# A change to a kernel

A Trainium2 kernel in Tile. Each change is traced through the code before it is run; then its result is given, and at the end why.

## The inputs

From the reference program:

~~~python
D_MODEL = 1024
BATCH = 1
SEQ = 2048
DEPTH = 1
DEC_BATCH = 8
DEC_SEQ = 8
PAST_LEN = 4096
PAGE_SIZE = 128
HEAD_DIM = 64
D_ATTN = D_MODEL // 2
D_RWKV = D_MODEL - D_ATTN
N_HEADS = D_ATTN // HEAD_DIM
N_KV_HEADS = 2
GQA_GROUP = N_HEADS // N_KV_HEADS
D_KV = N_KV_HEADS * HEAD_DIM
WINDOW = 128
BLOCK = 128
ROPE_THETA = 10000.0
RWKV_HEADS = D_RWKV // HEAD_DIM
D_DECAY_LORA = 32
D_A_LORA = 32
D_GATE_LORA = 96
D_SHIFT = 3 * D_RWKV + D_DECAY_LORA + D_A_LORA + D_GATE_LORA
D_IN = D_ATTN + 2 * D_KV + D_SHIFT
D_FF = 2816
CONV_W = 3
RMS_EPS = 1e-6
GN_EPS = 64e-5
NEG_INF = -1e30
kernel_name = "hymba_swa_sink_rwkv7_convffn_step"
_drawn_inputs = setup_inputs
def setup_inputs(seed: int = 0) -> dict:
    key = jax.random.key(seed)
    ks = jax.random.split(key, 32)
    nrm = lambda i, shape, s: jax.random.normal(ks[i], shape, jnp.float32) * s
    unif = lambda i, shape, lo, hi: jax.random.uniform(ks[i], shape, jnp.float32, lo, hi)
    L = DEPTH
    return {
        "x_prompt": nrm(0, (BATCH, SEQ, D_MODEL), 1.0),
        "x_sample": nrm(1, (DEC_BATCH, DEC_SEQ, D_MODEL), 1.0),
        "cache_k_win": nrm(2, (L, DEC_BATCH, WINDOW, N_KV_HEADS, HEAD_DIM), 1.0),
        "cache_v_win": nrm(3, (L, DEC_BATCH, WINDOW, N_KV_HEADS, HEAD_DIM), 1.0),
        "state_shift": nrm(4, (L, DEC_BATCH, D_SHIFT), 1.0),
        "state_wkv": nrm(5, (L, DEC_BATCH, RWKV_HEADS, HEAD_DIM, HEAD_DIM), 0.3),
        "state_conv": nrm(6, (L, DEC_BATCH, CONV_W - 1, D_FF), 1.0),
        "g_pre_mix": 1.0 + nrm(7, (L, D_MODEL), 0.05),
        "w_in": nrm(8, (L, D_MODEL, D_IN), D_MODEL ** -0.5),
        "attn_sinks": nrm(9, (L, N_HEADS), 0.5),
        "mu_shift": unif(10, (L, D_SHIFT), 0.0, 1.0),
        "w0": unif(11, (L, D_RWKV), -1.5, 1.5),
        "w_decay_up": nrm(12, (L, D_DECAY_LORA, D_RWKV), 0.1),
        "a0": nrm(13, (L, D_RWKV), 0.1),
        "w_a_up": nrm(14, (L, D_A_LORA, D_RWKV), 0.1),
        "w_g_up": nrm(15, (L, D_GATE_LORA, D_RWKV), D_GATE_LORA ** -0.5),
        "k_k": 0.85 + nrm(16, (L, D_RWKV), 0.05),
        "k_a": 1.0 + nrm(17, (L, D_RWKV), 0.05),
        "r_k": nrm(18, (L, RWKV_HEADS, HEAD_DIM), 0.1),
        "gn_w": 1.0 + nrm(19, (L, D_RWKV), 0.05),
        "gn_b": nrm(20, (L, D_RWKV), 0.01),
        "w_out": nrm(21, (L, D_MODEL, D_MODEL), D_MODEL ** -0.5),
        "g_post_mix": 1.0 + nrm(22, (L, D_MODEL), 0.05),
        "g_pre_ffn": 1.0 + nrm(23, (L, D_MODEL), 0.05),
        "w_ffn_in": nrm(24, (L, D_MODEL, 2 * D_FF), D_MODEL ** -0.5),
        "conv_w": nrm(25, (L, CONV_W, D_FF), CONV_W ** -0.5),
        "conv_b": nrm(26, (L, D_FF), 0.01),
        "w_ffn_out": nrm(27, (L, D_FF, D_MODEL), D_FF ** -0.5),
        "g_post_ffn": 1.0 + nrm(28, (L, D_MODEL), 0.05),
    }
def setup_inputs(seed=0):
    import zlib
    import numpy as np
    out = dict(_drawn_inputs(seed))
    spreads = {}
    factors = {'attn_sinks': 8.0, 'k_k': 4.585, 'gn_b': 7.68, 'conv_b': 8.0}
    for name, (base, spread) in spreads.items():
        noise = np.random.default_rng([zlib.crc32(name.encode()), seed]).standard_normal(out[name].shape)
        drawn = base * np.exp(spread * noise) if base else spread * noise
        out[name] = __import__('jax').numpy.asarray(drawn.astype(out[name].dtype))
    for name, factor in factors.items():
        out[name] = (out[name] * factor).astype(out[name].dtype)
    return out
~~~

## The kernel

This version passes the check below. Parts that the changes do not touch are left out, as marked.

~~~python
import math
from contextlib import ExitStack
import numpy as np
import concourse.bass as bass
import concourse.tile as tile
from concourse import mybir
F32 = mybir.dt.float32
F32R = mybir.dt.float32r
I32 = mybir.dt.int32
AF = mybir.ActivationFunctionType
ALU = mybir.AluOpType
AX = mybir.AxisListType
PSUM = bass.MemoryType.PSUM
DRAM = bass.MemoryType.DRAM
D = 1024
KT = 8
HD = 64
NH = 8
WIN = 128
DB = 8
DS = 8
NS = DB * DS
FF = 2816
NF = FF // 128
DSH = 1696
RMS_EPS = 1e-6
GN_EPS = 64e-5
T = 256
CH = 64
NC_ = T // CH
TW = T + NS
NB = T // 128
CDEC = math.exp(-0.5)
NEG = -1e30
UW, GW = 288, 512 + NS
XB, WB, XT = 10, 7, 3
V_MU, V_W0, V_A0, V_KK, V_KA, V_RK, V_GW, V_GB, V_GPRE = 0, 14, 18, 22, 26, 30, 34, 38, 42
NV = 50
def newton(v, out, src, scale, eps, tmp):
    x, t = tmp
    v.tensor_scalar(out=x, in0=src, scalar1=scale, scalar2=eps, op0=ALU.mult, op1=ALU.add)
    v.tensor_scalar(out=out.bitcast(I32), in0=x.bitcast(I32), scalar1=1, scalar2=None, op0=ALU.arith_shift_right)
    v.tensor_scalar(out=out.bitcast(I32), in0=out.bitcast(I32), scalar1=-1.0, scalar2=float(0x5F3759DF), op0=ALU.mult, op1=ALU.add)
    for _ in range(3):
        v.tensor_tensor(out=t, in0=out, in1=out, op=ALU.mult)
        v.scalar_tensor_tensor(out=t, in0=t, scalar=-0.5, in1=x, op0=ALU.mult, op1=ALU.mult)
        v.scalar_tensor_tensor(out=out, in0=t, scalar=1.5, in1=out, op0=ALU.add, op1=ALU.mult)
def rsqrt(nc, pool, out, src, scale, eps, n, p, tag="nr"):
    newton(nc.vector, out, src, scale, eps, [pool.tile([128, 8], F32, tag=tag, name=f"nr{i}", bufs=2)[:p, :n] for i in range(2)])
def units(n):
    m = (n + UW - 1) // UW
    return [(i * (n // m), n // m) for i in range(m)]
class Seg:
    BUFS = {"k": 4}
    SHARED = {"v", "bv", "e", "arbk"}
    def __init__(self, c0, n, nb, nl, cl, sfx, scanm, prev, nxt):
        self.c0, self.n, self.nb, self.nl, self.cl, self.sfx = c0, n, nb, nl, cl, sfx
        self.scanm, self.prev, self.next = scanm, prev, nxt
class Mixer:
    def __init__(self, tc, nc, a, seq, oT, pools):
        self.tc, self.nc, self.a, self.seq, self.oT = tc, nc, a, seq, oT
        self.cp, self.sp, self.pp, self.dp = pools
        self.ip = self.sp
        self.gps = ExitStack()
        self.gp = self.gps.enter_context(tc.tile_pool(name="gp", bufs=2))
        self.banks = {}
        self.k_prev = None
        self.v_prev = None
        self.consts()
    def t2(self, name, w=512, p=128, dt=F32, tag="t2", bufs=None):
        t = self.sp.tile([128, w], dt, tag=tag, name=name, **({"bufs": bufs} if bufs else {}))
        return t if p == 128 else t[:p]
    def b4(self, shape, name, tag):
        return self.sp.tile(shape, F32, tag=tag, name=name, bufs={"G": 4, "s": 2, "Gs": 1, "st": 4, "um": 1}[tag])
    def ps(self, name, tag="wk"):
        tag = self.banks.get(tag, tag)
        return self.pp.tile([128, 512], F32, tag=tag, name=name, bufs={"gm": 2, "in": 1, "at": 2, "wk": 2, "py": 1}[tag])
    def rsqrt(self, out, src, scale, eps, n, p=128, tag="nr"):
        rsqrt(self.nc, self.sp, out, src, scale, eps, n, p, tag)
    def consts(self):
        nc, cp, a = self.nc, self.cp, self.a
        for n, shape in (("vec", [128, NV]), ("ident", [128, 128]), ("ones", [128, 128])):
            t = cp.tile(shape, F32, name=n)
# ... lines 84 to 87 left out
        self.omu = cp.tile([128, 14], F32, name="omu")
        v.tensor_scalar(out=self.omu, in0=vec[:, V_MU:V_MU + 14], scalar1=-1.0, scalar2=1.0, op0=ALU.mult, op1=ALU.add)
        self.hw0 = cp.tile([128, 4], F32, name="hw0")
        v.tensor_scalar(out=self.hw0, in0=vec[:, V_W0:V_W0 + 4], scalar1=0.5, scalar2=None, op0=ALU.mult)
        self.ha0 = cp.tile([128, 4], F32, name="ha0")
        v.tensor_scalar(out=self.ha0, in0=vec[:, V_A0:V_A0 + 4], scalar1=0.5, scalar2=None, op0=ALU.mult)
        self.hka = cp.tile([128, 4], F32, name="hka")
        v.tensor_scalar(out=self.hka, in0=vec[:, V_KA:V_KA + 4], scalar1=0.5, scalar2=None, op0=ALU.mult)
        self.oka = cp.tile([128, 4], F32, name="oka")
        v.tensor_scalar(out=self.oka, in0=vec[:, V_KA:V_KA + 4], scalar1=-0.5, scalar2=1.0, op0=ALU.mult, op1=ALU.add)
        self.scanm = cp.tile([128, TW], F32, name="scanm")
# ... lines 99 to 101 left out
        self.carry = cp.tile([128, 14, 1], F32, name="carry")
        nc.gpsimd.memset(self.carry, 0.0)
        self.nshift = cp.tile([128, 14, 8], F32, name="nshift")
        nc.gpsimd.memset(self.nshift, 0.0)
        self.S = []
        for i in range(2):
            s = cp.tile([128, 4, 128], F32, name=f"S{i}")
# ... lines 109 to 111 left out
    def more_consts(self):
        nc, cp, a = self.nc, self.cp, self.a
        for n, shape in (("sel", [128, 32]), ("blockones", [128, 128]),
                         ("wkmask", [128, 128]), ("amask", [128, 256]), ("sink", [128, 8]), ("g_up", [96, 512]),
                         ("smask", [128, 128]), ("samask", [128, 160]), ("ssink", [128, 2]), ("sshift", [128, 14, 8])):
            t = cp.tile(shape, F32, name=n)
            nc.sync.dma_start(out=t, in_=a[n])
            setattr(self, n, t)
    def stacks(self):
        nc, cp, a = self.nc, self.cp, self.a
# ... lines 122 to 126 left out
        for j in range(2):
            w = cp.tile([96, 512], F32R, name=f"lw{j}")
# ... lines 129 to 135 left out
        self.sel2 = cp.tile([40, 512], F32R, name="sel2")
        self.d2 = cp.tile([40, TW], F32R, name="d2")
# ... lines 138 to 141 left out
    def stack(self, t, s, j):
        nc = self.nc
        x = self.sp.tile([96, s.n], F32R, tag=f"ls{j}" + s.sfx, name="ls", bufs=1)
        q, o = slice(32 * j, 32 * j + 32), slice(32 - 32 * j, 64 - 32 * j)
        nc.scalar.copy(out=x[q], in_=t[q])
        nc.vector.tensor_copy(out=x[64:96], in_=t[q])
        nc.vector.tensor_tensor(out=x[o], in0=t[q], in1=x[q].bitcast(F32), op=ALU.subtract)
        return x
    def vcol(self, base, i, p=128):
        return self.vec[:p, base + i:base + i + 1]
    def prep_x(self, t0, n, c0):
        nc, sp, a = self.nc, self.sp, self.a
        xhi, xlo = self.xhi, self.xlo
        nt = (n + 127) // 128
        ss = sp.tile([128, 4], F32, tag="ss", name="ss", bufs=2)
# ... lines 157 to 163 left out
        rs = sp.tile([128, 4], F32, tag="rs", name="rs", bufs=2)
        self.rsqrt(rs[:w, :nt], ss[:w, :nt], 1.0 / D, RMS_EPS, nt, w)
        pb = self.ps("rb_ps", "in")
        for i in range(nt):
            dg = sp.tile([128, 128], F32, tag="dg", name="dg", bufs=1)
            nc.vector.tensor_scalar(out=dg[:w, :w], in0=self.ident[:w, :w], scalar1=rs[:w, i:i + 1], scalar2=None, op0=ALU.mult)
            nc.tensor.matmul(pb[:, i * 128:i * 128 + w], self.ones[:w, :], dg[:w, :w], start=True, stop=True)
        rb = self.t2("rb", w=T, tag="rb", bufs=1)
        nc.scalar.copy(out=rb[:, :n], in_=pb[:, :n])
# ... lines 173 to 179 left out
    def gemm(self, src, m):
# ... lines 181 to 184 left out
        for k0 in (0, KT // 2):
            w = gp.tile([128, KT // 2, 128], F32, tag="w", name="w", bufs=3)
            nc.sync.dma_start(out=w[:, :, :m], in_=src[:, k0:k0 + KT // 2, :])
            wh = gp.tile([128, KT // 2, 128], F32R, tag="wh", name="wh", bufs=3)
            nc.scalar.copy(out=wh[:, :, :m], in_=w[:, :, :m])
            wl = gp.tile([128, KT // 2, 128], F32R, tag="wl", name="wl", bufs=3)
            nc.gpsimd.tensor_tensor(out=wl[:, :, :m], in0=w[:, :, :m], in1=wh[:, :, :m].bitcast(F32), op=ALU.subtract)
            halves.append((k0, wh, wl))
        ps = self.ps("gm", "gm")
# ... lines 194 to 201 left out
    def f(self, s, tag, name, bufs):
        own = s.sfx and tag not in Seg.SHARED
        return self.sp.tile([128, s.n], F32, tag=tag + s.sfx if own else tag, name=name + s.sfx, bufs=Seg.BUFS.get(tag, 1) if own else bufs)
    def shift(self, i, pss, tag, bufs):
        nc, sp = self.nc, self.sp
        outs = []
        m = pss[0].shape[0]
        for s, ps in zip(self.segs, pss):
            r3 = lambda t: t.rearrange("p (b l) -> p b l", l=s.nl)
            out = self.f(s, tag, tag, bufs)
            h = sp.tile([128, s.nb, s.nl + 1], F32, tag="h" + s.sfx, name="h", bufs=2)[:m]
# ... lines 213 to 221 left out
    def rwkv_inputs(self):
# ... lines 223 to 229 left out
        for s, t in zip(segs, sg):
# ... lines 231 to 233 left out
            s.EC = self.sp.tile([128, s.n // s.cl, 4], F32, tag="ec" + s.sfx, name="ec", bufs=2)
# ... lines 235 to 243 left out
        for s, ps in zip(segs, pss):
# ... lines 245 to 255 left out
    def pair_inputs(self, s, p, k, r, vt):
        nc, sp, v = self.nc, self.sp, self.nc.vector
# ... lines 258 to 269 left out
        e1 = sp.tile([128, n // s.cl, s.cl + 1], F32, tag="e1" + s.sfx, name="e1", bufs=2)
# ... lines 271 to 274 left out
        ar = sp.tile([128, n // 64, 128], F32, tag="arbk", name="ar", bufs=16)
        bk = sp.tile([128, n // 64, 128], F32, tag="arbk", name="bk", bufs=16)
# ... lines 277 to 296 left out
    def scores(self, G, ars, bks, mask):
        nc = self.nc
        pe, po = self.ps("sc_e"), self.ps("sc_o")
        for p in range(4):
            nc.tensor.matmul(pe[:, 128 * p:128 * p + 128], bks[p][0:64], ars[p][0:64], start=True, stop=True)
            nc.tensor.matmul(po[:, 128 * p:128 * p + 128], bks[p][64:128], ars[p][64:128], start=True, stop=True)
        m = mask.unsqueeze(1).to_broadcast([128, 4, 128])
        Gv = G.rearrange("p (q e) t -> p e q t", e=2)
        for i, ps in enumerate((pe, po)):
            nc.vector.tensor_tensor(out=Gv[:, i], in0=ps.rearrange("p (q t) -> p q t", t=128), in1=m, op=ALU.mult)
        return G
    def invert(self, Gs, steps):
        nc, sp, v = self.nc, self.sp, self.nc.vector
# ... lines 310 to 312 left out
        dg = self.dp.tile([128, 1024], F32, tag="dg", name="dgr")
# ... lines 314 to 319 left out
        gb = self.ip.tile([128, 32, 32], F32, tag="iv", name="gb", bufs=3)
        nc.sync.dma_start(out=gb[:nb], in_=dg[:nb, :].rearrange("q (s t) -> q s t", t=32))
        tt = self.ip.tile([128, 32, 32], F32, tag="iv", name="tt", bufs=3)
        tmp = self.ip.tile([128, 32, 32], F32, tag="iv", name="tmp", bufs=3)
# ... lines 324 to 336 left out
        nc.scalar.copy(out=xx[:nb], in_=tt[:nb].rearrange("q s t -> q t s"))
        dx = self.dp.tile([128, 1024], F32, tag="dx", name="dxr")
        nc.sync.dma_start(out=dx[:nb, :], in_=xx[:nb].rearrange("q s t -> q (s t)"))
        if full:
            dt = self.dp.tile([128, 1024], F32, tag="dt", name="dtr")
            nc.scalar.dma_start(out=dt[:nb, :], in_=tt[:nb].rearrange("q s t -> q (s t)"))
        for c, G in enumerate(Gs):
# ... lines 344 to 347 left out
            if full:
                zt = sp.tile([64, 256], F32, tag="zt", name="zt", bufs=2)
# ... lines 350 to 360 left out
    def bk_tok(self, bks, name):
        nc = self.nc
        ps = self.ps("bkt")
        for p in range(4):
            nc.tensor.transpose(ps[:, 128 * p:128 * p + 128], bks[p], self.ident)
        t = self.t2(name, tag="bkt", bufs=2)
        nc.scalar.copy(out=t, in_=ps)
        return t
# ... lines 369 to 384 left out
    def outputs(self, py, G, uv, state):
        nc = self.nc
        hq = [slice(64 * h, 64 * h + 64) for h in range(NH)]
        for p in range(4):
            for i, (l, r) in enumerate(state(p)):
                nc.tensor.matmul(py[:, 128 * p:128 * p + 128], l, r, start=p == 0 and i == 0, stop=False)
        for h in range(NH):
            nc.tensor.matmul(py[:, hq[h]], G[:, h, 64:128], uv[:, hq[h]], start=False, stop=h == NH - 1)
    def chain(self, s, Gs):
        nc, sp, v = self.nc, self.sp, self.nc.vector
        AR, BK, V, EC = s.AR, s.BK, s.V, s.EC
        hh = [slice(0, 64), slice(64, 128)]
# ... lines 397 to 400 left out
        for c in range(NC_):
# ... lines 402 to 415 left out
            se = sp.tile([128, 4, 64], F32, tag="se", name="se", bufs=1)
# ... lines 417 to 427 left out
                py = self.ps("py", "py")
# ... lines 429 to 432 left out
    def groupnorm(self, y, w=128):
        nc, sp, v = self.nc, self.sp, self.nc.vector
        y3 = y[:w].rearrange("q (h d) -> q h d", d=HD)
        st = sp.tile([128, 8], F32, tag="st", name="st", bufs=4)[:w]
# ... lines 437 to 441 left out
        var = sp.tile([128, 8], F32, tag="st", name="var", bufs=4)[:w]
        v.tensor_reduce(out=var, in_=sq.rearrange("q (h d) -> q h d", d=HD), op=ALU.add, axis=AX.X)
        rs = sp.tile([128, 8], F32, tag="st", name="rsg", bufs=4)[:w]
        self.rsqrt(rs, var, 1.0 / HD, GN_EPS, 8, w, "nrg")
        v.tensor_tensor(out=y3, in0=y3, in1=rs.unsqueeze(2).to_broadcast([w, 8, HD]), op=ALU.mult)
    def finish(self, ys, s, t0):
        nc, v = self.nc, self.nc.vector
        n, BV, sg = s.n, s.BV, s.sg
# ... lines 450 to 464 left out
    def qkv(self, g):
        nc, sp, a, v = self.nc, self.sp, self.a, self.nc.vector
        segs = self.segs
        for s in segs:
# ... lines 469 to 472 left out
            s.q = sp.tile([128, 4, s.n], F32, tag="q" + s.sfx, name="q", bufs=1)
# ... lines 474 to 485 left out
        for s, ps in zip(segs, self.gemm(a["w_all"][17], 128)):
# ... lines 487 to 489 left out
            s.vts = sp.tile([w, s.n // w, 128], F32, tag="vt" + s.sfx, name="vts", bufs=1 if s.sfx else 2)
# ... lines 491 to 494 left out
    def softmax(self, s, w, sink, nh, kw):
        nc, sp, v = self.nc, self.sp, self.nc.vector
        small = lambda n: sp.tile([128, 8], F32, tag="sm", name=n, bufs=10)[:w, :nh]
# ... lines 498 to 503 left out
        for h in range(nh):
            nc.scalar.activation(out=s[:, h, :], in_=s[:, h, :], func=AF.Exp, bias=nm[:, h:h + 1], accum_out=den[:, h:h + 1])
        v.tensor_tensor(out=den, in0=den, in1=es, op=ALU.add)
        v.reciprocal(out=den, in_=den)
        for h in range(nh):
            v.tensor_scalar(out=s[:, h, :], in0=s[:, h, :], scalar1=den[:, h:h + 1], scalar2=None, op0=ALU.mult)
    def attend(self, g, s):
        nc, sp, v = self.nc, self.sp, self.nc.vector
        q, kx, vts = s.q, s.kx, s.vts
        blocks = []
        for i in range(NB):
            if i > 0:
                blocks.append(([(kx[:, 128 * i - 128:128 * i + 128], 256)], [vts[:, i - 1, :], vts[:, i, :]]))
            elif self.k_prev is not None:
                blocks.append(([(self.k_prev[:, T - 128:T], 128), (kx[:, 0:128], 128)], [self.v_prev[:, NB - 1, :], vts[:, 0, :]]))
            else:
                blocks.append(([(kx[:, 0:128], 128)], [vts[:, 0, :]]))
        self.k_prev, self.v_prev = kx, vts
        def scores(i, kv):
            keys, vs = blocks[i]
            kw = 128 * len(vs)
            sk = self.b4([128, 4, 256], "s", "s")
            mask = self.amask[:, 256 - kw:256].unsqueeze(1).to_broadcast([128, 2, kw])
            q_ = slice(64 * kv, 64 * kv + 64)
            for gg in range(2):
                pk = self.ps("sc", "at")
                for j in range(2):
                    o = 0
                    for kk, n in keys:
                        nc.tensor.matmul(pk[:, kw * j + o:kw * j + o + n], q[q_, 2 * gg + j, 128 * i:128 * i + 128], kk[q_],
                                         start=True, stop=True)
                        o += n
                v.scalar_tensor_tensor(out=sk[:, 2 * gg:2 * gg + 2, 0:kw], in0=pk[:, 0:2 * kw].rearrange("p (j k) -> p j k", k=kw),
                                       scalar=0.125, in1=mask, op0=ALU.mult, op1=ALU.add)
            self.softmax(sk[:, :, 0:kw], 128, self.sink[:, 4 * kv:4 * kv + 4], 4, kw)
            return sk
        po = [None]
        def values(i, kv, sk):
            vs = blocks[i][1]
            if kv == 0:
                po[0] = self.ps("po", "py")
            for kb in range(len(vs)):
                pt = self.ps("ppt", "at")
                for gi in range(4):
                    nc.tensor.transpose(pt[:, 128 * gi:128 * gi + 128], sk[:, gi, 128 * kb:128 * kb + 128], self.ident)
                pT = self.t2("pT", tag="pT", bufs=2)
                nc.scalar.copy(out=pT, in_=pt)
                nc.tensor.matmul(po[0][64 * kv:64 * kv + 64, :], vs[kb][:, 64 * kv:64 * kv + 64], pT, start=kb == 0, stop=kb == len(vs) - 1)
            if kv == 1:
                o = self.t2("ao", tag="pT", bufs=2)
                nc.scalar.copy(out=o, in_=po[0])
                nc.sync.dma_start(out=self.oT[0:4, :, T * g + 128 * i:T * g + 128 * i + 128].rearrange("j p t -> p j t"),
                                  in_=o.rearrange("p (j t) -> p j t", t=128))
        last = None
        for i in range(NB):
            for kv in range(2):
                sk = scores(i, kv)
                if last:
                    values(*last)
                last = (i, kv, sk)
        values(*last)
    def sample_attend(self, sg):
        nc, sp, a, v = self.nc, self.sp, self.a, self.nc.vector
        q, kx, vnew = sg.q, sg.kx, sg.vts[:, 0, :]
        kc, vc = [self.b4([128, DB, 128], x, "st") for x in ("kc", "vc")]
        nc.sync.dma_start(out=kc, in_=a["ckT"])
        nc.scalar.dma_start(out=vc, in_=a["cv"].rearrange("b s d -> s b d"))
        qs = sp.tile([128, DB, 4, DS], F32, tag="bkt", name="qs", bufs=2)
        for b in range(DB):
            nc.gpsimd.tensor_copy(out=qs[:, b], in_=q[:, :, DS * b:DS * b + DS])
        o = self.t2("sao", w=256, tag="bkt", bufs=2)
        for hb in range(2):
            s = sp.tile([128, 2, 192], F32, tag="rhs", name="ssc", bufs=2)
            for kv in range(2):
                q_ = slice(64 * kv, 64 * kv + 64)
                pk = self.ps("ssc", "at")
                for b in range(4):
                    nc.tensor.matmul(pk[32 * b:32 * b + 32, 0:128], qs[q_, 4 * hb + b].rearrange("p g l -> p (g l)"), kc[q_, 4 * hb + b, :],
                                     start=True, stop=True)
                nc.tensor.matmul(pk[:, 128:192], qs[q_, 4 * hb:4 * hb + 4].rearrange("p b g l -> p (b g l)"), kx[q_],
                                 start=True, stop=True)
                v.scalar_tensor_tensor(out=s[:, kv, 0:128], in0=pk[:, 0:128], scalar=0.125, in1=self.samask[:, 0:128], op0=ALU.mult, op1=ALU.add)
                m0 = 128 + 32 * hb
                v.memset(s[:, kv, 128:192], NEG)
                v.scalar_tensor_tensor(out=s[:, kv, m0:m0 + 32], in0=pk[:, m0:m0 + 32], scalar=0.125, in1=self.samask[:, 128:160],
                                       op0=ALU.mult, op1=ALU.add)
            self.softmax(s, 128, self.ssink, 2, 192)
            po = self.ps("spo", "at")
            for kv in range(2):
                pt = self.ps("spt", "at")
                nc.tensor.transpose(pt[:, 0:128], s[:, kv, 0:128], self.ident)
                nc.tensor.transpose(pt[0:64, 128:256], s[:, kv, 128:192], self.ident)
                pT = self.t2("spT", tag="y", bufs=1)
                nc.scalar.copy(out=pT[:, 0:128], in_=pt[:, 0:128])
                nc.scalar.copy(out=pT[0:64, 128:256], in_=pt[0:64, 128:256])
                q_ = slice(64 * kv, 64 * kv + 64)
                nc.tensor.matmul(po[q_, 0:128], vnew[:, q_], pT[0:64, 128:256], start=True, stop=False)
                for b in range(4):
                    nc.tensor.matmul(po[q_, 32 * b:32 * b + 32], vc[:, 4 * hb + b, q_], pT[:, 32 * b:32 * b + 32], start=False, stop=b == 3)
            nc.scalar.copy(out=o.rearrange("p (g b l) -> p b g l", g=4, l=DS)[:, 4 * hb:4 * hb + 4],
                           in_=po[:, 0:128].rearrange("p (b g l) -> p b g l", g=4, l=DS))
        nc.sync.dma_start(out=self.oT[0:4, :, self.seq:self.seq + NS].rearrange("j p t -> p j t"),
                          in_=o.rearrange("p (j t) -> p j t", t=NS))
    def sample_rwkv(self, s):
        nc, sp, a, v = self.nc, self.sp, self.a, self.nc.vector
        hh = [slice(0, 64), slice(64, 128)]
        SAR, SBK, V, SEC = [t[:, 0, :] for t in s.AR], [t[:, 0, :] for t in s.BK], s.V, s.EC
        G = s.G
        pv = self.ps("svt")
        for p in range(4):
            nc.tensor.transpose(pv[:64, 128 * p:128 * p + 128], V[p], self.ident)
        uv = self.t2("uvs", tag="bkt", bufs=2)
        nc.scalar.copy(out=uv[64:128], in_=pv[0:64])
        bkt = self.bk_tok(SBK, "bkts")
        bm = self.t2("bm", tag="bm", bufs=1).rearrange("q (b t) -> q b t", t=64)
        nc.scalar.dma_start(out=bm, in_=a["bmask"])
        sts = []
        for p in range(4):
            st = self.b4([128, DB, 128], "st0", "st")
            nc.gpsimd.memset(st, 0.0)
            for q in hh:
                nc.sync.dma_start(out=st[q, :, q], in_=a["s0T"][p, q])
            sts.append(st)
        def masked(x):
            def state(p):
                am = sp.tile([128, DB, 64], F32, tag="rhs", name="am", bufs=2)
                nc.gpsimd.tensor_tensor(out=am, in0=SAR[p][:, x:x + 64].unsqueeze(1).to_broadcast([128, DB, 64]), in1=bm, op=ALU.mult)
                return [(am[:, b, :], sts[p][:, b, :]) for b in range(DB)]
            return state
        self.solve(G, uv, masked(0))
        py = self.ps("spy", "py")
        self.outputs(py[0:64], G, uv, masked(64))
        y = self.t2("ysm", tag="y", bufs=1)
        nc.scalar.copy(out=y[0:64], in_=py[0:64])
        rm = sp.tile([128, DB], F32, tag="rm", name="rm", bufs=1)
        nc.scalar.dma_start(out=rm, in_=a["rowm2"])
        for p in range(4):
            um = self.b4([128, DB, 128], "um", "um")
            nc.gpsimd.tensor_tensor(out=um, in0=uv[:, 128 * p:128 * p + 128].unsqueeze(1).to_broadcast([128, DB, 128]),
                            in1=rm.unsqueeze(2).to_broadcast([128, DB, 128]), op=ALU.mult)
            st = sts[p]
            sn = sp.tile([128, DB, 64], F32, tag="rhs", name="sn", bufs=2)
            for hb in range(2):
                pS = self.ps("spS")
                nc.tensor.matmul(pS, bkt[:, 128 * p:128 * p + 128], um[:, 4 * hb:4 * hb + 4].rearrange("q b d -> q (b d)"),
                                 start=True, stop=True)
                p4 = pS.rearrange("q (b d) -> q b d", d=128)
                for q in hh:
                    v.tensor_tensor(out=sn[q, 4 * hb:4 * hb + 4], in0=p4[q, :, q], in1=st[q, 4 * hb:4 * hb + 4, q], op=ALU.add)
            nc.gpsimd.tensor_tensor(out=sn, in0=sn, in1=SEC[:, :, p].unsqueeze(2).to_broadcast([128, DB, 64]), op=ALU.mult)
            nc.sync.dma_start(out=a["o_wkv_s"][p], in_=sn)
        self.groupnorm(y, NS)
        self.finish([y], s, self.seq)
    def sample_place(self, on):
        self.sp, self.banks = (self.tp, {"wk": "gm", "py": "in", "at": "gm"}) if on else (self.ip, {})
    def sample_scores(self, sm):
        self.tp = self.gps.enter_context(self.tc.tile_pool(name="tp", bufs=1, reuse_waits="tile"))
        self.sample_place(True)
        sm.G = self.b4([128, NH, 128], "Gs", "Gs")
        self.scores(sm.G, [t[:, 0, :] for t in sm.AR], [t[:, 0, :] for t in sm.BK], self.smask)
        self.invert([sm.G], DS)
        self.sample_place(False)
    def sample(self, sm):
        nc, a = self.nc, self.a
        self.sample_place(True)
        self.sample_rwkv(sm)
        self.sample_attend(sm)
        pk = self.ps("pks", "at")
        nc.tensor.transpose(pk[:NS, 0:128], sm.kx, self.ident)
        ks = self.sp.tile([NS, 128], F32, tag="bm", name="ks", bufs=1)
        nc.scalar.copy(out=ks, in_=pk[:NS, 0:128])
        for new, old, t in (("o_k_s", "ck", ks), ("o_v_s", "cv", sm.vts[:, 0, :])):
            nc.sync.dma_start(out=a[new][:, 0:WIN - DS, :], in_=a[old][:, DS:, :])
            for b in range(DB):
                nc.scalar.dma_start(out=a[new][b, WIN - DS:, :], in_=t[DS * b:DS * b + DS])
        nc.scalar.dma_start(out=a["o_shift_s"], in_=self.nshift)
        self.sample_place(False)
    def start(self, g, sample):
        gp = self.gp
        pr = Seg(0, T, 1, T, CH, "", self.scanm[:, 0:T], self.carry, self.carry)
        sm = Seg(T, NS, DB, DS, DS, "_s", self.scanm[:, T:TW], self.sshift if sample else None, self.nshift)
        self.segs = [pr, sm] if sample else [pr]
        self.xhi = gp.tile([128, KT, TW], F32R, tag="xhi", name="xhi", bufs=1)
        self.xlo = gp.tile([128, KT, TW], F32R, tag="xlo", name="xlo", bufs=1)
        self.prep_x(T * g, T, 0)
        if sample:
            self.prep_x(self.seq, NS, T)
    def group(self, g, sample, last, nxt):
        nc, a = self.nc, self.a
        pr, sm = self.segs[0], self.segs[-1]
        self.rwkv_inputs()
        self.qkv(g)
        if nxt:
            self.start(*nxt)
        else:
            self.gps.close()
        if sample:
            self.sample_scores(sm)
# ... lines 702 to 704 left out
        self.attend(g, pr)
        if sample:
            self.sample(sm)
        ys = self.chain(pr, Gs)
        for y in ys:
            self.groupnorm(y)
        self.finish(ys, pr, T * g)
        if last:
            nc.scalar.dma_start(out=a["o_k"], in_=pr.kx[:, T - 128:T])
            nc.scalar.dma_start(out=a["o_v"], in_=pr.vts[:, NB - 1, :])
            nc.scalar.dma_start(out=a["o_shift"], in_=self.carry[:, :, 0])
            for q in (slice(0, 64), slice(64, 128)):
                nc.scalar.dma_start(out=a["o_wkv"][q], in_=self.S[self.si][q, :, q])
def y_rows(y, c):
    return y[64 * (c % 2):64 * (c % 2) + 64]
def mix_phase(tc, nc, a, seq, oT):
    with tc.tile_pool(name="cp", bufs=1) as cp, tc.tile_pool(name="sp", bufs=2) as sp, \
            tc.tile_pool(name="pp", bufs=2, space=PSUM) as pp, tc.tile_pool(name="dp", bufs=2, space=DRAM) as dp:
        m = Mixer(tc, nc, a, seq, oT, (cp, sp, pp, dp))
        ng = seq // T
        smp = [g == ng - 1 for g in range(ng)]
        m.start(0, smp[0])
        m.more_consts()
        m.stacks()
        for g in range(ng):
            m.group(g, smp[g], g == ng - 1, (g + 1, smp[g + 1]) if g + 1 < ng else None)
        m.gps.close()
def split_weights(nc, pool, src, bufs, parts=None):
    w = pool.tile([128, D], F32, tag="w", name="w", bufs=3)
    nc.sync.dma_start(out=w, in_=src)
    wh = pool.tile([128, D], F32R, tag="wh", name="wh", bufs=bufs)
    wl = pool.tile([128, D], F32R, tag="wl", name="wl", bufs=bufs)
    nc.scalar.copy(out=wh, in_=w)
    nc.gpsimd.tensor_tensor(out=wl, in0=w, in1=wh.bitcast(F32), op=ALU.subtract)
    return wh, wl
class FFN:
    def __init__(self, tc, nc, a, seq, oT, x2, xn, pools):
        self.tc, self.nc, self.a, self.seq, self.oT, self.x2, self.xn = tc, nc, a, seq, oT, x2, xn
        self.cp, self.sp, self.pp = pools
        cp = self.cp
        self.ones = cp.tile([128, 128], F32, name="fones")
        nc.scalar.dma_start(out=self.ones, in_=a["ones"])
        self.gT = cp.tile([128, 3 * KT], F32, name="gT")
        nc.scalar.dma_start(out=self.gT, in_=a["gT"])
        self.cw = cp.tile([128, NF, 4], F32, name="cw")
        nc.scalar.dma_start(out=self.cw, in_=a["cw"])
        self.sconv = cp.tile([128, NF, DB, 2], F32, name="sconv")
        nc.scalar.dma_start(out=self.sconv, in_=a["sconv"])
        self.nconv = cp.tile([128, NF, DB, 2], F32, name="nconv")
        self.zcar = cp.tile([128, NF, 2], F32, name="zcar")
        nc.gpsimd.memset(self.zcar, 0.0)
    def ps(self, name, tag, bufs):
        return self.pp.tile([128, 512], F32, tag=tag, name=name, bufs=bufs)
    def t(self, tag, bufs, w, dt=F32, width=UW):
        return self.sp.tile([128, width], dt, tag=tag, name=tag, bufs=bufs)[:, :w]
    def weights(self, src):
        return split_weights(self.nc, self.sp, src, WB)
    def parts(self, hi, lo, src, eng):
        self.nc.scalar.copy(out=hi, in_=src)
        eng.tensor_tensor(out=lo, in0=src, in1=hi.bitcast(F32), op=ALU.subtract)
    def square(self, acc, x, first):
        nc = self.nc
        if first:
            nc.scalar.activation(out=acc, in_=x, func=AF.Square)
        else:
            sq = self.t("sq", 2, x.shape[1])
            nc.scalar.activation(out=sq, in_=x, func=AF.Square)
            nc.gpsimd.tensor_tensor(out=acc, in0=acc, in1=sq, op=ALU.add)
    def rms(self, acc, w):
        v = self.nc.vector
        ps = self.ps("ms", "o", 4)[:, :w]
        self.nc.tensor.matmul(ps, self.ones, acc, start=True, stop=True)
        r = self.t("rb", 2, w)
        newton(v, r, ps, 1.0 / D, RMS_EPS, [self.t("nr", 2, w) for _ in range(2)])
        return r
    def mixed(self, t0, w, tag=("mx", KT, UW)):
        nc, a, v = self.nc, self.a, self.nc.vector
        hi, lo, m, st = [], [], [], {}
        def load():
            for k in range(KT):
                r = self.t("r", 3, w)
                nc.sync.dma_start(out=r, in_=self.oT[k, :, t0:t0 + w])
                hi.append(self.t("oh", KT, w, F32R)), lo.append(self.t("ol", KT, w, F32R))
                self.parts(hi[k], lo[k], r, v)
        def product(c):
            wh, wl = self.weights(a["w_out"][c])
            ps = self.ps("mx", "o", 4)[:, :w]
            for i, (u, x) in enumerate(((wh, hi), (wh, lo), (wl, hi))):
                for k in range(KT):
                    nc.tensor.matmul(ps, u[:, 128 * k:128 * k + 128], x[k], start=i == 0 and k == 0, stop=i == 2 and k == KT - 1)
            m.append(self.t(tag[0], tag[1], w, F32, tag[2]))
            nc.scalar.copy(out=m[c], in_=ps)
            if c == 0:
                st["s"] = self.t("sa", 3, w)
            self.square(st["s"], m[c], c == 0)
        def norm():
            st["r"] = self.rms(st["s"], w)
        def residual(c0):
            if c0 == 0:
                st["s"] = self.t("sa", 3, w)
            for c in range(c0, c0 + KT // 2):
                x = self.t("xt", XT, w)
                nc.sync.dma_start(out=x, in_=a["xT"][:, c, t0:t0 + w])
                v.scalar_tensor_tensor(out=m[c], in0=m[c], scalar=self.gT[:, c:c + 1], in1=st["r"], op0=ALU.mult, op1=ALU.mult)
                v.tensor_tensor(out=m[c], in0=m[c], in1=x, op=ALU.add)
                nc.scalar.dma_start(out=self.x2[c, :, t0:t0 + w], in_=m[c])
                self.square(st["s"], m[c], c == 0)
        def store(c0):
            for c in range(c0, c0 + KT // 2):
                x = self.t("xt", XT, w)
                v.scalar_tensor_tensor(out=x, in0=m[c], scalar=self.gT[:, KT + c:KT + c + 1], in1=st["r"], op0=ALU.mult, op1=ALU.mult)
                nc.scalar.dma_start(out=self.xn[c, :, t0:t0 + w], in_=x)
        at = lambda f, c: lambda: f(c)
        two = lambda c: [product(c + i) for i in range(2)]
        rest = lambda: None
        return [load] + [at(two, c) for c in range(0, KT, 2)] + [rest, norm, at(residual, 0), at(residual, KT // 2), rest, norm,
                                                                 at(store, 0), at(store, KT // 2)]
    def load(self, t0, n, sample):
        nc, v = self.nc, self.nc.vector
        np_ = n - (NS if sample else 0)
        nblk = (n + 511) // 512
        blks = [(i * (n // nblk), n // nblk) for i in range(nblk)]
        xhi, xlo = [], []
        for k in range(KT):
            hi, lo = [self.t(x, XB, n, F32R, GW) for x in ("xhi", "xlo")]
            for o, w in units(n):
                r = self.t("r", 3, w)
                nc.sync.dma_start(out=r, in_=self.xn[k, :, t0 + o:t0 + o + w])
                self.parts(hi[:, o:o + w], lo[:, o:o + w], r, v)
            xhi.append(hi), xlo.append(lo)
        return t0, n, np_, blks, xhi, xlo, sample
    def project(self, grp, accs, fc, hid, w2):
        nc, v = self.nc, self.nc.vector
        for o, w in grp[3]:
            for c in range(KT):
                q = slice(128 * c, 128 * c + 128)
                ps = self.ps("pf", "o", 4)[:, :w]
                for j in range(2):
                    (hh, hl), (wh, wl) = hid[j], w2[j]
                    nc.tensor.matmul(ps, wh[:, q], hh[:, o:o + w], start=j == 0, stop=False)
                    nc.tensor.matmul(ps, wh[:, q], hl[:, o:o + w], start=False, stop=False)
                    nc.tensor.matmul(ps, wl[:, q], hh[:, o:o + w], start=False, stop=j == 1)
                acc = accs[c][:, o:o + w]
                if fc == 0:
                    v.tensor_copy(out=acc, in_=ps)
                else:
                    v.tensor_tensor(out=acc, in0=acc, in1=ps, op=ALU.add)
            if fc == NF - 2:
                for p, m in units(w):
                    late = self.close([x[:, o + p:o + p + m] for x in accs], grp[0] + o + p, m, grp[-1])
                    if grp[-1]:
                        late()
                    else:
                        self.steps.insert(0, late)
    def close(self, acc, t0, w, last):
        nc, a, v = self.nc, self.a, self.nc.vector
        xs = []
        def load():
            xs.append(self.t(*(("ol", KT) if last else ("xt", XT)), w))
            nc.sync.dma_start(out=xs[-1], in_=self.x2[len(xs) - 1, :, t0:t0 + w])
        s = self.t("sa", 3, w)
        for c in range(KT):
            self.square(s, acc[c], c == 0)
        def late():
            r = self.rms(s, w)
            for c in range(KT):
                if c == 0:
                    for _ in range(KT if last else XT):
                        load()
                x = xs[c]
                v.scalar_tensor_tensor(out=acc[c], in0=acc[c], scalar=self.gT[:, 2 * KT + c:2 * KT + c + 1], in1=r, op0=ALU.mult, op1=ALU.mult)
                v.tensor_tensor(out=x, in0=x, in1=acc[c], op=ALU.add)
                nc.scalar.dma_start(out=a["y"][c, :, t0:t0 + w], in_=x)
                if len(xs) < KT:
                    load()
        return late
    def run(self, groups):
        a = self.a
        self.steps = []
        todo = None
        steps = lambda t0, n, _: [s for o, w in units(n) for s in self.mixed(t0 + o, w)]
        t0, n, _ = groups[0]
        first = [s for i, (o, w) in enumerate(units(n)) for s in self.mixed(t0 + o, w, ("acc", KT, GW) if i else ("mx", KT, UW))]
        m = len(first) // 2
        for i in range(m + 5):
            for j in (i, m + i - 5):
                if i < m if j == i else j >= m:
                    first[j]()
        nxt = self.load(*groups[0])
        for gi in range(len(groups)):
            grp = nxt
            t0, n, np_, blks, xhi, xlo, sample = grp
            self.steps += steps(*groups[gi + 1]) if gi + 1 < len(groups) else []
            accs = None
            for fc in range(0, NF, 2):
                hid = []
                for f in range(fc, fc + 2):
                    hid.append(self.hidden(f, xhi, xlo, n, np_, blks, sample))
                    self.step()
                w2 = [self.weights(a["w2"][f]) for f in range(fc, fc + 2)]
                if todo:
                    self.project(*todo)
                    if fc:
                        self.step()
                if accs is None:
                    accs = [self.t("acc", KT, n, F32, GW) for _ in range(KT)]
                todo = (grp, accs, fc, hid, w2)
            if gi + 1 < len(groups):
                nxt = self.load(*groups[gi + 1])
        self.project(*todo)
    def step(self):
        if self.steps:
            self.steps.pop(0)()
    def hidden(self, f, xhi, xlo, n, np_, blks, sample):
        nc, sp, a, v = self.nc, self.sp, self.a, self.nc.vector
        pss = []
        for g in range(2):
            wh, wl = self.weights(a["w1"][f, g])
            out = []
            for o, w in blks:
                ps = self.ps("pz", "z", 4)
                for k in range(KT):
# ... lines 927 to 929 left out
                    nc.tensor.matmul(ps[:, :w], wl[:, c], xhi[k][:, o:o + w], start=False, stop=k == KT - 1)
                out.append(ps)
            pss.append(out)
        cw = lambda j: self.cw[:, f, j:j + 1]
        z = sp.tile([128, 580], F32, tag="zz", name="zz", bufs=2)
        c = sp.tile([128, GW], F32, tag="c", name="c", bufs=2)
        nc.gpsimd.tensor_copy(out=z[:, 0:2], in_=self.zcar[:, f, :])
        zs = None
        if sample:
            zs = sp.tile([128, DB, DS + 2], F32, tag="zs", name="zs", bufs=2)
            nc.gpsimd.tensor_copy(out=zs[:, :, 0:2], in_=self.sconv[:, f])
        for ps, (o, w) in zip(pss[0], blks):
            m = min(w, np_ - o)
            nc.scalar.copy(out=z[:, 2 + o:2 + o + m], in_=ps[:, :m])
            if m < w:
                nc.scalar.copy(out=zs[:, :, 2:], in_=ps[:, m:w].rearrange("p (b l) -> p b l", l=DS))
            nc.scalar.activation(out=c[:, o:o + w], in_=ps[:, :w], func=AF.Identity, scale=cw(2), bias=cw(3))
        for j in range(2):
            v.scalar_tensor_tensor(out=c[:, :np_], in0=z[:, j:j + np_], scalar=cw(j), in1=c[:, :np_], op0=ALU.mult, op1=ALU.add)
            if sample:
                cs = c[:, np_:n].rearrange("p (b l) -> p b l", l=DS)
                v.scalar_tensor_tensor(out=cs, in0=zs[:, :, j:j + DS], scalar=cw(j), in1=cs, op0=ALU.mult, op1=ALU.add)
        nc.gpsimd.tensor_copy(out=self.zcar[:, f, :], in_=z[:, np_:np_ + 2])
        if sample:
            nc.gpsimd.tensor_copy(out=self.nconv[:, f], in_=zs[:, :, DS:DS + 2])
        nc.scalar.activation(out=c[:, :n], in_=c[:, :n], func=AF.Silu)
        for ps, (o, w) in zip(pss[1], blks):
            v.tensor_tensor(out=c[:, o:o + w], in0=c[:, o:o + w], in1=ps[:, :w], op=ALU.mult)
        hh = sp.tile([128, GW], F32R, tag="hh", name="hh", bufs=4)
        hl = sp.tile([128, GW], F32R, tag="hl", name="hl", bufs=4)
        nc.scalar.copy(out=hh[:, :n], in_=c[:, :n])
        nc.gpsimd.tensor_tensor(out=hl[:, :n], in0=c[:, :n], in1=hh[:, :n].bitcast(F32), op=ALU.subtract)
        return hh, hl
    def finish(self):
        self.nc.scalar.dma_start(out=self.a["o_conv"], in_=self.zcar)
        self.nc.scalar.dma_start(out=self.a["o_conv_s"], in_=self.nconv)
def ffn_phase(tc, nc, a, seq, oT, x2, xn):
    with tc.tile_pool(name="cp2", bufs=1, reuse_waits="tile") as cp, tc.tile_pool(name="sp2", bufs=2, reuse_waits="tile") as sp, \
            tc.tile_pool(name="pp2", bufs=2, space=PSUM, reuse_waits="tile") as pp:
        m = FFN(tc, nc, a, seq, oT, x2, xn, (cp, sp, pp))
        starts = list(range(0, seq, 512))
        m.run([(t0, min(512, seq - t0) + (NS if t0 == starts[-1] else 0), t0 == starts[-1]) for t0 in starts])
        m.finish()
def layout(inp):
    f = lambda x: np.ascontiguousarray(x, dtype=np.float32)
    o = {}
    xp, xs = np.asarray(inp["x_prompt"])[0], np.asarray(inp["x_sample"]).reshape(NS, D)
    seq = xp.shape[0]
    x = np.concatenate([xp, xs], 0)
    n = x.shape[0]
    o["x"] = f(x)
    o["xT"] = f(x.T.reshape(KT, 128, n).transpose(1, 0, 2))
    w = np.asarray(inp["w_in"])[0]
    kt = lambda c: c.reshape(KT, 128, -1).transpose(1, 0, 2)
    rw = w[:, 768:]
    tiles = [rw[:, 512 + 128 * p:640 + 128 * p] for p in range(4)]
    tiles += [rw[:, 128 * p:128 * p + 128] for p in range(4)]
    tiles += [rw[:, 1024 + 128 * p:1152 + 128 * p] for p in range(4)]
    hq = lambda h: w[:, 64 * h:64 * h + 64]
    tiles += [np.concatenate([hq(g), hq(g + 4)], 1) for g in range(4)]
    tiles += [w[:, 512:640], w[:, 640:768]]
    o["w_all"] = f(np.stack([kt(t) for t in tiles]))
    o["w_l"] = f(kt(rw[:, 1536:]))
    def shift_tiles(v):
        v = np.asarray(v, np.float32).reshape(-1, DSH)
        out = np.zeros((14, 128, v.shape[0]), np.float32)
        for p in range(4):
            out[p] = v[:, 512 + 128 * p:640 + 128 * p].T
            out[4 + p] = v[:, 128 * p:128 * p + 128].T
            out[8 + p] = v[:, 1024 + 128 * p:1152 + 128 * p].T
        out[12, :64] = v[:, 1536:1600].T
        out[13, :96] = v[:, 1600:].T
        return out
# ... lines 1003 to 1011 left out
    o["ssink"] = f(np.tile(np.repeat(sink.reshape(2, 4).T, DS, axis=0), (4, 1)))
# ... lines 1013 to 1028 left out
    o["sconv"] = f(np.asarray(inp["state_conv"])[0].reshape(DB, 2, NF, 128).transpose(3, 2, 0, 1))
    o["gT"] = f(np.stack([np.asarray(inp[k])[0] for k in ("g_post_mix", "g_pre_ffn", "g_post_ffn")]).reshape(3 * KT, 128).T)
    o.update(constants(seq))
    return o, seq
def constants(seq):
    o = {}
    i = np.arange(128)
    o["ident"] = np.eye(128, dtype=np.float32)
    o["ones"] = np.ones((128, 128), np.float32)
    o["blockones"] = ((i[:, None] // 64) == (i[None] // 64)).astype(np.float32)
    sel = np.zeros((128, 4, 8), np.float32)
# ... lines 1040 to 1050 left out
    l, b = i % DS, i // 32
    sa = np.zeros((128, 160), np.float32)
    sa[:, :128] = np.where(np.arange(128)[None] >= l[:, None], 0.0, NEG)
    c = np.arange(32)
    sa[:, 128:] = np.where((c[None] // DS == b[:, None]) & (c[None] % DS <= l[:, None]), 0.0, NEG)
    o["samask"] = sa
    bm = np.zeros((128, DB, 64), np.float32)
    for b in range(DB):
# ... lines 1059 to 1063 left out
    pos = np.concatenate([np.arange(seq), np.tile(4096 + np.arange(DS), DB)]).astype(np.float32)
    ang = inv[:, None] * pos[None]
    cos, sin = np.cos(ang), np.sin(ang)
    o["cosT"] = np.ascontiguousarray(np.tile(cos, (4, 1)), dtype=np.float32)
    o["sinT"] = np.ascontiguousarray(np.concatenate([-sin, sin, -sin, sin], 0), dtype=np.float32)
    return o
def out_shapes(seq):
    return {"y": (KT, 128, seq + NS), "o_k": (128, 128), "o_v": (128, 128), "o_shift": (128, 14), "o_wkv": (128, 4, 64),
            "o_conv": (128, NF, 2), "o_k_s": (DB, WIN, 128), "o_v_s": (DB, WIN, 128), "o_shift_s": (128, 14, DB),
            "o_wkv_s": (4, 128, DB, HD), "o_conv_s": (128, NF, DB, 2)}
# ... lines 1074 to 1076 left out
    def unshift(t):
        t = t.transpose(1, 0, 2)
        rows = [t[4 + p] for p in range(4)] + [t[p] for p in range(4)] + [t[8 + p] for p in range(4)] + [t[12, :64], t[13, :96]]
        return np.concatenate(rows, 0).T
# ... lines 1081 to 1094 left out
def program(tc, nc, a, seq):
    with tc.tile_pool(name="xd", bufs=1, space=DRAM) as xd:
        oT = xd.tile([KT, 128, seq + NS], F32, name="oT")
        x2 = xd.tile([KT, 128, seq + NS], F32, name="x2d")
        xn = xd.tile([KT, 128, seq + NS], F32, name="xnd")
        mix_phase(tc, nc, a, seq, oT)
        ffn_phase(tc, nc, a, seq, oT, x2, xn)
def kernel(**inputs):
    import concourse.bacc as bacc
    from concourse.bass_utils import run_bass_kernel_spmd
    arrays, seq = layout(inputs)
    nc = bacc.Bacc("TRN2", target_bir_lowering=False, num_devices=1)
    a = {n: nc.dram_tensor("in_" + n, x.shape, mybir.dt.from_np(x.dtype), kind="ExternalInput").ap() for n, x in arrays.items()}
    for n, shape in out_shapes(seq).items():
        a[n] = nc.dram_tensor("out_" + n, shape, F32, kind="ExternalOutput").ap()
    with tile.TileContext(nc) as tc:
        program(tc, nc, a, seq)
    r = run_bass_kernel_spmd(nc, [{"in_" + n: x for n, x in arrays.items()}], core_ids=[0]).results[0]
    return assemble({n: r["out_" + n] for n in out_shapes(seq)}, inputs, seq)
~~~

## The check

Each version is built for the chip and then run in the instruction-level simulator with its race detector on. The run must end, and the outputs must be finite and agree with the reference within bounds. A version can fail by a data race, a semaphore race, a deadlock, NaN or inf, wrong values, a read of memory that it has not written, or a refusal by the build. The simulator fills memory that was never written with NaN and refuses most reads of bytes that still belong to an earlier tile. Tile gives a tile its slot at its first write; tiles of one tag take their slots in the order in which the code first writes them, while other ready work may be reordered; a deadlock over slots is found when the kernel is built.

## Change 1, to the kernel above

~~~diff
--- before.py
+++ after.py
@@ -852,32 +852,32 @@
             if fc == NF - 2:
                 for p, m in units(w):
                     late = self.close([x[:, o + p:o + p + m] for x in accs], grp[0] + o + p, m, grp[-1])
-                    if grp[-1]:
-                        late()
-                    else:
-                        self.steps.insert(0, late)
+                    self.steps[0:0] = late
+                    while grp[-1] and self.steps:
+                        self.step()
     def close(self, acc, t0, w, last):
         nc, a, v = self.nc, self.a, self.nc.vector
         xs = []
         def load():
             xs.append(self.t(*(("ol", KT) if last else ("xt", XT)), w))
-            nc.sync.dma_start(out=xs[-1], in_=self.x2[len(xs) - 1, :, t0:t0 + w])
+            nc.sync.dma_start(out=xs[-1], in_=self.x2[len(xs) - 2, :, t0:t0 + w])
         s = self.t("sa", 3, w)
         for c in range(KT):
             self.square(s, acc[c], c == 0)
-        def late():
-            r = self.rms(s, w)
-            for c in range(KT):
+        def norm():
+            xs.append(self.rms(s, w))
+        def residual(c0):
+            for c in range(c0, c0 + KT // 2):
                 if c == 0:
                     for _ in range(KT if last else XT):
                         load()
-                x = xs[c]
-                v.scalar_tensor_tensor(out=acc[c], in0=acc[c], scalar=self.gT[:, 2 * KT + c:2 * KT + c + 1], in1=r, op0=ALU.mult, op1=ALU.mult)
+                x = xs[c + 1]
+                v.scalar_tensor_tensor(out=acc[c], in0=acc[c], scalar=self.gT[:, 2 * KT + c:2 * KT + c + 1], in1=xs[0], op0=ALU.mult, op1=ALU.mult)
                 v.tensor_tensor(out=x, in0=x, in1=acc[c], op=ALU.add)
                 nc.scalar.dma_start(out=a["y"][c, :, t0:t0 + w], in_=x)
-                if len(xs) < KT:
+                if len(xs) <= KT:
                     load()
-        return late
+        return [norm, lambda: residual(0), lambda: residual(KT // 2)]
     def run(self, groups):
         a = self.a
         self.steps = []
~~~

### Trace

1. The diff by hunk.
   - `project`: `late` was a callable. It is now a list spliced in by `self.steps[0:0] = late`. For the last group, `while grp[-1] and self.steps: self.step()` replaces `late()`.
   - `close.load`: the `x2` index becomes `len(xs) - 2`; tags `xt` (3 slots) or `ol` (8).
   - `close.late` is split into `norm` (appends the `rb` tile as `xs[0]`; tags `o`, `nr`, `rb`) and `residual(c0)` over four chunks each (`acc`, `xt`/`ol`, DRAM `x2` and `y`).
   - `return` gives three callables instead of one.

2. Is the index shift consistent? `norm` appends r, so `len(xs)` is 1. The first `load` makes it 2 and reads `x2[0]`; the eighth makes it 9 and reads `x2[7]`. `x = xs[c + 1]` gives chunk 0 at c=0, chunk 4 at c=4 and chunk 7 at c=7. The guard `len(xs) <= KT` allows loads while the loaded count is at most 7. In the non-last case c=0 preloads three, c=0..4 each load one more, and c=5 sees `len(xs)` 9 and stops. In the last case eight are loaded at c=0 and none after. Every chunk is loaded once, under the name that reads it. The lambdas hold constants and each `close` call has its own `xs`. Closed.

3. Last-group loop: `n` is 576, so `nblk` is 2 and the blocks are 288 wide; `units(288)` gives one unit. By the final `project` the list should be empty, so the splice puts in three steps and the loop pops all three before the next block. This runs in the order of the old `late()`. `ol` has 8 slots, filled by 8 loads per close. Closed.

4. Does the step budget hold, so that `self.load(*groups[gi + 1])` never reads an unwritten `xn`? One `mixed` has 1 + 4 + 8 = 13 steps, and two units make 26. A middle group now adds 2 units x 3 = 6, hence 32. The calls to `step()` number 22 after `hidden` plus 10 for nonzero `fc`, also 32. The last call comes after `project` at fc=20, ahead of the load. It fits exactly, so that question closes on `if fc: self.step()`.

5. Where do the six steps now run? Take gi=1. At fc=0, `hidden(0)` and `hidden(1)` each pop a step: `mixed`'s `load` and `two(0)`. Then `self.project(*todo)` runs with group 0's `todo`, whose fc is 20 = NF-2. Here `blks` is [(0, 512)] and `units(512)` is two units of 256. Each splice goes to the front, so the order is norm1, res1(0), res1(4), norm0, res0(0), res0(4). With fc=0 there is no step after this `project`. `accs` is then made for group 1; no slot is taken yet, since a slot comes at the first write.

6. At fc=2: `hidden(2)` then norm1; `hidden(3)` then res1(0). Next comes `self.project(*todo)` with group 1's fc=0. Its `if fc == 0: v.tensor_copy(out=acc, in_=ps)` is the first write of the eight new `acc` tiles. After it, `if fc: self.step()` pops res1(4). At fc=4, norm0 and res0(0) follow, and res0(4) comes after that iteration's `project`. Before the change two pops held both whole `late` calls, so both preceded this `project`.

7. Do the new `acc` tiles have slots? `accs = [self.t("acc", KT, n, F32, GW) for _ in range(KT)]` gives the tag 8 slots. Group 0's eight tiles hold them all. `x[:, o + p:o + p + m]` are views of those tiles, so unit 0's res0(0) still reads and writes tiles 0..3 and res0(4) tiles 4..7. No old tile can be released before unit 0's residuals, which are written later than the new first writes. Later position alone does not prove a hang, because ready work may be moved ahead. The question is whether unit 0's residuals can become ready while the new first write waits.

8. What do they need? res0(0) needs `xs[0]`, made by norm0 through `self.rms(s, w)`. That does `ps = self.ps("ms", "o", 4)` and a matmul into it, so it needs an `o` slot. `project` takes `ps = self.ps("pf", "o", 4)` eight times for the fc=0 products, in code before norm0's `ms`. Tiles of one tag are first written in code order, so norm0's `ms` comes after all eight `pf` tiles.
   - `pf` 0..3 can be filled by the six matmuls each.
   - `pf` 0 is freed only by `v.tensor_copy(out=acc, in_=ps)` into new `acc` 0.
   - That copy needs an `acc` slot, and none is free until res0(0) or res0(4) finishes.
   - At least `pf` 4..7 therefore cannot be first written, and norm0's `ms` cannot either.
   - Without `ms` there is no r for unit 0, so no res0 runs.

   The cycle is closed: new `acc` -> old `acc` release -> res0 -> norm0's `ms` -> `o` slots -> `pf` -> new `acc`. No reordering across tags helps, as each link is data or the order of one tag.

9. Could some old `acc` tile escape the cycle? `close` squares all eight and `residual` covers c 0..7 for each unit; unit 0's columns 0..255 of every tile are pending. There is no escape. The earlier use of tag `acc` by the second `mixed` of `first` is drained into `xn` before group 0 and adds no slots.

10. Other rings, briefly. `sa` (3): at the splice the `mixed` sum, s0 and s1 fill three, and no fourth is written before norm1 and norm0 in code. `rb` (2): unit 1's r lives to res1(4), and norm0's r is the second, so two suffice. `xt` (3): the DMAs of one `residual` recycle as each `y` store ends; unit 0's loads follow unit 1's last chunk in code. In `residual` the per-partition scalar and tensor operands are the same SBUF tiles as before, legal on the vector engine. These close.

11. Weighing: index shift, step count and last-group drain hold. The `acc`/`o` cycle of step 8 does not depend on the schedule and arises at group 1, fc=2, where the slots are assigned, so it should be met at build time before any value is computed. The forecast is a deadlock over slots.

Verdict before the run: it deadlocks (chance of passing: 3 in 100).

### Result

The version deadlocked.

~~~text
DeadlockException: Deadlock detected!
Tile zs_28541 (needed by I-28542, InstTensorCopy from kernel.py::940) is waiting for a slot of tag 'zs' (without tag= or offset=, a tile's tag is its name) of pool 'sp2' (bufs=2); all of that tag's slots are held by zs_28141, zs_28276.
Tile oh_22912 (needed by I-22914, InstTensorCopy from kernel.py::763) is waiting for a slot of tag 'oh' (without tag= or offset=, a tile's tag is its name) of pool 'sp2' (bufs=8); all of that tag's slots are held by oh_20768, oh_20774, oh_20780, oh_20786, oh_20792, oh_20798, oh_20804, oh_20810.
Tile r_22928 (needed by I-22929, InstDMACopy from kernel.py::786) is waiting for a slot of tag 'r' (without tag= or offset=, a tile's tag is its name) of pool 'sp2' (bufs=3); all of that tag's slots are held by r_22910, r_22916, r_22922.
Tile acc_21083 (needed by I-21305, InstTensorCopy from kernel.py::849) is waiting for a slot of tag 'acc' (without tag= or offset=, a tile's tag is its name) of pool 'sp2' (bufs=8); all of that tag's slots are held by acc_17529, acc_17530, acc_17531, acc_17532, acc_17533, acc_17534, acc_17535, acc_17536.
Tile pf_21330 (needed by I-21331, InstMatmult from kernel.py::844) is waiting for a slot of tag 'o' of pool 'pp2' (bufs=4); all of that tag's slots are held by pf_21298, pf_21306, pf_21314, pf_21322.
Tile xt_21554 (needed by I-21555, InstDMACopy from kernel.py::863) is waiting for a slot of tag 'xt' (without tag= or offset=, a tile's tag is its name) of pool 'sp2' (bufs=3); all of that tag's slots are held by xt_21545, xt_21547, xt_21549.
Tile hh_21448 (needed by I-21450, InstTensorCopy from kernel.py::960) is waiting for a slot of tag 'hh' (without tag= or offset=, a tile's tag is its name) of pool 'sp2' (bufs=4); all of that tag's slots are held by hh_20762, hh_20886, hh_21163, hh_21256.
[cut]
~~~

## Trying a fix

Step 8 found this fault: acc_21083, for I-21305, waits on acc_17529 to acc_17536, while pf_21330 waits on four held `o` tiles, pf_21298 to pf_21322. A repair must pop all six `close` steps before group 1's first `project`; the message is cut.

~~~diff
--- before.py
+++ after.py
@@ -901,9 +901,10 @@
                 for f in range(fc, fc + 2):
                     hid.append(self.hidden(f, xhi, xlo, n, np_, blks, sample))
-                    self.step()
+                    for _ in range(2 if gi and fc == 2 else 1):
+                        self.step()
                 w2 = [self.weights(a["w2"][f]) for f in range(fc, fc + 2)]
                 if todo:
                     self.project(*todo)
-                    if fc:
+                    for _ in range(1 if fc else 2):
                         self.step()
                 if accs is None:
~~~

Two steps follow the old group's last `project`, then two follow each of `hidden(2)` and `hidden(3)`. All six precede the new `acc` writes, and the order within `o`, `xt`, `rb` and `sa` returns to that of the passing kernel. A middle group has 36 pops for 32 steps; group 0 keeps 32 for 26. The pieces stay separate. The remaining risk is a hidden hazard from the changed interleaving across tags, which looks small. Chance of passing: 90 in 100.

The patched version passed the check.

The run confirms the cure for the check; the patched version was not run on a chip. The three-way split stays, but all six steps now pop in pairs. "must pop all six" says more than the run shows: step 8's cycle opens once norm0's `ms` precedes the new `pf` tiles. Splicing both norms ahead of the residuals is another place to mend, not run. Neither of the two changed loops was tested alone.

## Why change 1 failed

The rule that decides the case is stated with the check: tiles of one tag are first written in the order in which the code writes them. So work that must free a slot cannot take its own tile from a tag behind tiles that need all of that tag's slots and are freed only by the writers that wait for the first slot. Before the change each `late` was one step, so the pops after `hidden(2)` and `hidden(3)` finished both units ahead of the new `acc` tiles.

On a chip. The build stops while the instructions are being ordered, so no program exists and nothing reaches a chip.

The trace in hindsight. Step 8 decided it and holds, with steps 5 and 6 supplying the schedule of six steps and two pops before `project`. The message shows the held slots that step 8 derived. The patched version leaves the index shift of step 2 and the last-group loop of step 3 as the change wrote them, and it passed, so both are borne out. Step 4's exact fit was not put to the test: the patched version has four pops to spare in a middle group.

To carry over. When deferred work is cut into more steps, count the pops before the next first write of a tag whose slots that work still holds, and check whether the delayed steps need another tag (here `o`) that the waiting writer's sources already fill.
